# A change to a kernel

A Trainium2 kernel in raw Bass. Each change is traced through the code before it is run; then its result is given, and at the end why.

## The inputs

From the reference program:

~~~python
D_MODEL = 1024
BATCH = 1
SEQ = 256
DEPTH = 1
N_HEADS = 8
HEAD_DIM = 64
N_KV = 2
GQA = N_HEADS // N_KV
CMP_BLOCK = 32
CMP_STRIDE = 16
SLC_BLOCK = 64
N_SLC = 16
WINDOW = 512
Q_BLOCK = 128
SLC_Q_BLOCK = 64
FORCE_SCORE = 1e4
SCALE = 1.0 / math.sqrt(HEAD_DIM)
CONV_WIDTH = D_MODEL
CONV_K = 3
D_FF = 4 * D_MODEL
EPS = 1e-6
NEG_INF = -1e30
QW = N_HEADS * HEAD_DIM
KVW = N_KV * HEAD_DIM
SPLITS = (QW, KVW, KVW, KVW, KVW, KVW, KVW, 3 * N_HEADS,
          CONV_WIDTH, CONV_WIDTH, CONV_WIDTH, D_MODEL, D_MODEL)
PROJ_WIDTH = sum(SPLITS)
SPLIT_POINTS = tuple(int(v) for v in np.cumsum(SPLITS)[:-1])
N_MEM = 256
CONV_CH = D_MODEL
CONV_WIDTH_2 = 31
HEAD_DIM_2 = D_MODEL // N_HEADS
ATTN_W = N_HEADS * HEAD_DIM_2
IDX_HEADS = 8
IDX_DIM = 64
TOPK_MAX = 256
X_HEADS = 4
X_HEAD_DIM = 128
X_W = X_HEADS * X_HEAD_DIM
D_FF_2 = 4 * D_MODEL
IN_SIZES = (CONV_CH, CONV_CH, ATTN_W, ATTN_W, ATTN_W, IDX_HEADS * IDX_DIM, IDX_DIM, IDX_HEADS, D_MODEL, D_MODEL)
def setup_inputs(seed=0):
    out = dict(first_inputs(seed))
    for name, value in second_inputs(seed + 1).items():
        if name != "x":
            out[name + "_2"] = value
    return out
def setup_inputs(seed=0):
    import zlib
    import numpy as np
    out = dict(_drawn_inputs(seed))
    spreads = {}
    factors = {'q_norm_g': 3.203,
     'k_norm_g': 3.974,
     'cmp_pos_k': 8.0,
     'norm_mix_g_2': 5.628,
     'b_gate_2': 8.0,
     'conv_b_2': 6.58,
     'conv_ln_g_2': 8.0,
     'conv_ln_b_2': 8.0,
     'norm_x_g_2': 8.0,
     'norm_mem_g_2': 8.0,
     'norm_ffn_g_2': 11.317,
     'norm_final_g_2': 8.061}
    for name, (base, spread) in spreads.items():
        noise = np.random.default_rng([zlib.crc32(name.encode()), seed]).standard_normal(out[name].shape)
        drawn = base * np.exp(spread * noise) if base else spread * noise
        out[name] = __import__('jax').numpy.asarray(drawn.astype(out[name].dtype))
    for name, factor in factors.items():
        out[name] = (out[name] * factor).astype(out[name].dtype)
    return out
~~~

## The kernel

This version passes the check below. Parts that the changes do not touch are left out, as marked.

~~~python
from contextlib import ExitStack
import numpy as np
import concourse.bass as bass
from concourse import mybir
F32 = mybir.dt.float32
F32R = mybir.dt.float32r
ALU = mybir.AluOpType
ACT = mybir.ActivationFunctionType
AX = mybir.AxisListType
P = 128
D = 1024
UC = 1024
NRAW = 5
NW = 5
EPS = 1e-6
# ... lines 16 to 19 left out
                  ("lng", 8), ("lnb", 8), ("normx", 8), ("normmem", 8), ("normffn", 8), ("qg", 1), ("kg", 3),
                  ("posk", 16), ("posv", 16)):
    PRM[_name] = _n
    _n += _w
NPRM = _n
CS = {"ident": 0, "ones": 128, "dist": 256, "causal": 640, "mhalf": 1024, "end": 1025}
C2 = {"cbias": 0, "cmask": 480, "end": 960}
SEG = ((0, 128), (128, 384))
# ... lines 28 to 33 stand in the diff
def build(nc, A, out):
    ctx = ExitStack()
    with ctx:
        def sb(name, cols, dt=F32):
            return ctx.enter_context(nc.sbuf_tensor(name, [P, cols], dt))
        def sem(name):
            return ctx.enter_context(nc.semaphore(name))
        raw = [sb(f"raw{i}", UC) for i in range(NRAW)]
# ... lines 42 to 44 left out
        ZT = sb("ZT", 8 * 512, F32R)
        OT = sb("OT", 8 * 512, F32R)
        X = sb("X", 2 * D)
# ... lines 48 to 51 left out
        PB = [ctx.enter_context(nc.psum_tensor(f"pb{i}", [P, 512], F32)) for i in range(8)]
# ... lines 53 to 78 left out
        XS = work(W0 + 4096, "XS", 2048)
        MEM = work(W0 + 10480, "MEM", 2048)
        MSQ = work(W0 + 8192, "MSQ", 1024)
# ... lines 82 to 103 left out
        GF = work(W0, "GF", 1024)
# ... lines 105 to 108 left out
        def mhalf(rows, n):
            return CST[0:rows, CS["mhalf"]:CS["mhalf"] + 1].broadcast_to([rows, n])
        def prm(name, i=0, n=1, rows=P):
            return PR[0:rows, PRM[name] + i:PRM[name] + i + n]
        st_end = [0]
        def st(n):
            st_end[0] += n
# ... lines 116 to 121 stand in the diff
        SS, SA, RS = ([st(16), st(4), st(4)] for _ in range(3))
        XR = st(2)
        GG, GE = st(48), st(48)
        ggv = GG.rearrange("p (t b h) -> p t b h", t=2, b=3)
        CM, CSUM, CRI, CGI = st(16), st(16), st(16), st(16)
        KSS, KSA, KRS = st(1)[0:30, :], st(1)[0:30, :], st(1)[0:30, :]
        IM, INM, ISM, IRI, IGI = ([st(2) for _ in range(4)] for _ in range(5))
        M8 = [[st(8), st(8)] for _ in range(2)]
        WI = st(16)
        units = []
        first, count, kind = {}, {}, {}
        order = []
        def group(name, how, w, n0, n=512, kts=8, kt0=0):
            first[name], count[name], kind[name] = len(units), kts // 2, how
# ... lines 136 to 143 left out
        for nm, o in (("c0", 2328), ("x0", 3352), ("c1", 2840), ("x1", 3864), ("b0", 1304), ("b1", 1816)):
# ... lines 145 to 171 left out
        first["b2_ki"], count["b2_ki"], kind["b2_ki"] = len(units), 1, "one"
# ... lines 173 to 203 left out
        tile_at, out_at, bank_of, bank_free = {}, {}, {}, {}
        n_tile, n_out, begin, left = 0, {"a": 0, "d": 0}, 0, [None] * 4
        for name in order:
            end = (unit_done, first[name] + count[name])
# ... lines 208 to 229 left out
        bg_in, gf_in, stored = sem("gate_bias_landed"), sem("final_gain_landed"), sem("stored")
        end_tile, end_x, end_g = sem("end_tile"), sem("end_x"), sem("end_gained")
        end_out = [sem("end_left"), sem("end_right")]
        xr_made = sem("cross_scale_made")
        squares, summed, factor, scaled = sem("squares_summed"), sem("mean_made"), sem("factor_made"), sem("rows_scaled")
# ... lines 235 to 259 left out
        right, h_sq, h_hi, h_lo = sem("right_half_copied"), sem("h_squared"), sem("h_hi_made"), sem("h_lo_made")
# ... lines 261 to 274 left out
        def sync_program(e):
            xv = A["x"].rearrange("o (t p) d -> p (o t) d", p=P)
            memv = A["mem_2"].rearrange("o (t p) d -> p (o t) d", p=P)
            outv = out.rearrange("o (t p) d -> p (o t) d", p=P)
            def load(u):
                parts, nk, n = units[u]
                view = raw[u % NRAW][:, 0:nk * n].rearrange("p (k n) -> p k n", k=nk)
                for src, c0, w in parts:
                    e.dma_start(view[:, :, c0:c0 + w], src).then_inc(raw_in[u % NRAW], 16)
            for t in range(2):
                e.dma_start(X[:, t * D:t * D + D], xv[:, t, :]).then_inc(x_in[t], 16)
# ... lines 286 to 292 left out
            b1, b2, f2 = first["b1_c0"], first["b2_cg0"], first["f2_up0"]
            for u in range(NRAW, NU):
# ... lines 295 to 298 left out
                if u == b1 + 46:
                    e.wait_ge(pv_done, 16)
                    for t in range(2):
                        e.dma_start(MEM[:, t * D:t * D + D], memv[:, t, :]).then_inc(mem_in[t], 16)
                for k, (at, name) in enumerate(((48, "b2_q1"), (58, "b2_gc0"), (62, "b2_gc1"), (66, "b2_ga0"))):
                    if u == b2 + at:
                        e.wait_ge(*out_at[name, 3 if k == 0 else 1])
                        src = A["b_gate_2"][:, 512 * k:512 * k + 512].broadcast_to([P, 512])
                        e.dma_start(BG[:, :], src).then_inc(bg_in, 16)
                if u == f2 + 24:
                    e.wait_ge(xv_done, 4)
                    e.dma_start(GF[:, :], A["norm_final_g_2"].broadcast_to([P, D])).then_inc(gf_in, 16)
# ... lines 311 to 321 stand in the diff
            def turn(o, s):
                n = s.shape[0]
                return e.transpose(o, s, ident[0:n, 0:n])
            def weights(u):
                _, nk, n = units[u]
                e.wait_ge(*((lo, u + 1) if u else (first_k, 2)))
                return (whi[u % NW][:, 0:nk * n].rearrange("p (k n) -> p k n", k=nk),
                        wlo[u % NW][:, 0:nk * n].rearrange("p (k n) -> p k n", k=nk))
# ... lines 330 to 332 left out
            def rows(name, T, ready, *sides):
                last = count[name] - 1
                for q in range(count[name]):
                    u = first[name] + q
                    n = units[u][2]
                    h, l = weights(u)
                    for t, k in ([(t, k) for t in range(2) for k in range(2)] if q == last else
# ... lines 340 to 347 left out
                        o = PB[bank_of[name, t]][:, 0:n]
                        a = kt * 512 + t * P
                        mm(o, T[:, a:a + P], h[:, k, :], kt == 0, False)
                        mm(o, T[:, a:a + P], l[:, k, :], False, False)
                        i = mm(o, T[:, a + 256:a + 256 + P], h[:, k, :], False, q == last and k == 1)
# ... lines 353 to 358 left out
            def cols_pair(name, T, ready, *sides):
                last = count[name] - 1
                for q in range(count[name]):
                    u = first[name] + q
                    h, l = weights(u)
                    for f in range(4):
                        o = PB[bank_of[name, f]]
                        if q == 0:
                            wait_bank(name, f)
                        for k in range(2):
# ... lines 369 to 371 left out
                            mm(o[:, :], h[:, k, f * P:f * P + P], T[:, kt * 512:kt * 512 + 512], kt == 0, False)
                            i = mm(o[:, 0:256], l[:, k, f * P:f * P + P], T[:, kt * 512:kt * 512 + 256],
# ... lines 374 to 380 left out
            def cols(name, T, ready, *sides):
                last = count[name] - 1
                for q in range(count[name] if name != "xq" else 2):
                    u = first[name] + q
                    h, l = weights(u)
                    for f in range(4):
                        o = PB[bank_of[name, f]][:, 0:256]
                        if q == 0:
                            wait_bank(name, f)
                        for k in range(2):
# ... lines 391 to 394 left out
                            mm(o, h[:, k, f * P:f * P + P], T[:, a:a + 256], kt == 0, False)
                            mm(o, h[:, k, f * P:f * P + P], T[:, a + 256:a + 512], False, False)
                            i = mm(o, l[:, k, f * P:f * P + P], T[:, a:a + 256], False, q == last and k == 1)
# ... lines 398 to 483 left out
            def attention1():
                for s in range(STEPS1):
# ... lines 486 to 507 left out
                    if s == 7:
                        e.wait_ge(kct_out, 1)
                        e.wait_ge(qk_out, 4)
                        for t in range(2):
                            for f in range(4):
                                for p in range(2):
                                    r = slice(64 * p, 64 * p + 64)
                                    a = 256 * t + 30 * f
                                    i = mm(PB[7 - p][:, a:a + 30], TT[r, TQ + f, t * P:t * P + P], KCT[r, :],
# ... lines 517 to 528 left out
                    if s in pair_of:
# ... lines 530 to 534 left out
                        for p in range(2):
                            r = slice(64 * p, 64 * p + 64)
                            mm(PB[4 + p][:, 0:128], TT[r, TQ + f, 0:128], TT[r, k, 0:128], True, False)
                        for p in range(2):
                            r = slice(64 * p, 64 * p + 64)
                            mm(PB[4 + p][:, 128:384], TT[r, TQ + f, 128:256], TT[r, k, 0:256], False,
# ... lines 541 to 550 left out
                    if s - 6 in pair_of:
# ... lines 552 to 559 left out
                        for p in range(2):
                            mm(PB[7][64 * p:64 * p + 64, 0:256], QKV[:, 0, v0:v0 + 64], PT[(2 * n + p) % 4][:, 0:256],
                               b == 0, False)
                        for p in range(2):
                            mm(PB[7][64 * p:64 * p + 64, 128:256], QKV[:, 1, v0:v0 + 64],
                               PT[(2 * n + p) % 4][:, 256:384], False, False).then_inc(pv_done, 1)
                        if b == 1:
                            for p in range(2):
                                i = mm(PB[7][64 * p:64 * p + 64, 0:256], KC[0:30, 64:128], PTC[:, 2 * f + p, :],
# ... lines 569 to 571 left out
            def down(tag, c, free):
                for i in range(2):
                    for n in range(2):
                        u = first[f"{tag}_dn{c}_{i}"] + n
                        h, l = weights(u)
                        for k in range(2):
                            kt = 2 * n + k
                            if i == 0:
                                e.wait_ge(h_lo, (32 if tag == "f2" else 0) + 4 * c + kt + 1)
                            for t in range(2):
                                if c == 0 and kt == 0 and free:
                                    e.wait_ge(*free(2 * i + t))
                                o = PB[4 + 2 * i + t][:, :]
                                a = (4 * (c % 2) + kt) * 512 + t * P
                                mm(o, ZT[:, a:a + P], h[:, k, :], c == 0 and kt == 0, False)
                                mm(o, ZT[:, a:a + P], l[:, k, :], False, False)
                                m = mm(o, ZT[:, a + 256:a + 256 + P], h[:, k, :], False, c == 7 and kt == 3)
                                if k == 1 and t == 1:
                                    m.then_inc(unit_done, 1)
# ... lines 591 to 609 stand in the diff
                        cols_pair(f"{tag}_up{c}", XT, t_ready(s), side)
                    if c == 8 and tag == "f2":
                        down_end()
                    elif c:
                        down(tag, c - 1, lambda j: (t_lo, t_at[s, j]))
            def conv_taps():
                for _ in range(10):
                    yield
                for f in range(PE_CONV, 8):
                    e.wait_ge(*out_at[f"b2_ca{f // 4}", f % 4])
                    for k in range(31):
                        n = 31 * (f - PE_CONV) + k
                        e.wait_ge(dg_made, n + 1)
                        mm(PB[f][:, 0:256], DG[:, P * (n % 4):P * (n % 4) + P], U2[:, f, k:k + 256], k == 0,
# ... lines 624 to 626 left out
            def attention2():
                for s in range(45):
# ... lines 629 to 633 left out
                    if s < 8 and s % 2 == 1:
# ... lines 635 to 639 left out
                        halves = [(p, slice(64 * p, 64 * p + 64), (KW, KI)[p][64 * p:64 * p + 64, :]) for p in range(2)]
                        for p, r, k in halves:
                            mm(PB[4 + p][:, 0:128], QI[r, s // 2, 0:128], k[:, 0:128], True, False)
                        for p, r, k in halves:
                            mm(PB[4 + p][:, 128:384], QI[r, s // 2, 128:256], k[:, 0:256], False,
                               True).then_inc(ix_done, 1)
                    h = (s - 24) // 2
                    if s % 2 == 0 and 0 <= h < 8:
                        e.wait_ge(*out_at[f"b2_q{h // 4}", h % 4])
                        e.wait_ge(sc_biased, 16 + h)
                        mm(PB[4][:, 0:128], QT2[:, h, 0:128], KT2[:, h, 0:128], True, False)
                        mm(PB[4][:, 128:384], QT2[:, h, 128:256], KT2[:, h, 0:256], False, True).then_inc(sc_done, 1)
# ... lines 652 to 659 left out
                    if s % 2 == 1 and 0 <= h < 8:
# ... lines 661 to 664 left out
                        mm(o[:, 0:256], V2[:, 0, h * P:h * P + P], PT[h % 4][:, 0:256], True, False)
                        mm(o[:, 128:256], V2[:, 1, h * P:h * P + P], PT[h % 4][:, 256:384], False,
                           True).then_inc(pv_done, 1)
                    yield
            def conv_norm():
                yield
                e.wait_ge(ln_tiles, 1)
                mm(PB[7][:, 0:256], ones, LNS[:, 0, :], True, True).then_inc(ln_sum, 1)
# ... lines 673 to 676 left out
                mm(PB[6][:, 0:256], ones, LNS[:, 1, :], True, True).then_inc(ln_sqs, 1)
                yield
            def busy(n):
                for _ in range(n):
                    mm(PB[3][:, 0:256], DG[:, 0:128], DG[:, 0:256], True, True)
# ... lines 682 to 684 left out
            for t in range(2):
                e.wait_ge(x_in[t], 16)
                for j in range(4):
                    for k in range(2):
                        c = t * D + (2 * j + k) * P
                        i = turn(PB[4 + j][:, k * 256 + t * P:k * 256 + t * P + P], X[:, c:c + P])
# ... lines 691 to 795 left out
        def scalar_program(e):
            n_act = [0]
            def step(i):
                i.then_inc(act_step, 1)
                n_act[0] += 1
            def copy(o, i, scale=1.0):
                return e.activation(o, i, ACT.Copy, scale=scale)
            made = [0]
            def make_hi():
# ... lines 805 to 813 left out
                copy(whi[u % NW][:, 0:c], raw[u % NRAW][:, 0:c]).then_inc(hi, 1)
# ... lines 815 to 826 left out
            def copy_col(name, f, dst):
                e.wait_ge(*tile_at[name, f])
                copy(dst, PB[bank_of[name, f]][:, 0:256]).then_inc(out_a, 1)
# ... lines 830 to 832 left out
            def copy_out(name, t, dst, scale=1.0):
                e.wait_ge(*tile_at[name, t])
                copy(dst, PB[bank_of[name, t]][:, 0:units[first[name]][2]], scale).then_inc(out_a, 1)
            def norm_square(n, src, i, t, dump=None):
                a = t * D + 512 * i
                e.activation(in_xs(i, t) if dump is None else dump, src[:, a:a + 512], ACT.Square,
                             accum_out=NS[n][t, i]).then_inc(squares, 1)
            def in_xs(i, t):
                return XS[:, t * D + 512 * i:t * D + 512 * i + 512]
            def make_t_hi(s, j, T):
# ... lines 843 to 848 left out
                else:
                    d = T[:, 2 * j * 512:(2 * j + 2) * 512].rearrange("p (k h n) -> p k h n", k=2, h=2)
                    copy(d[:, :, 0, :], PB[4 + j][:, :].rearrange("p (k n) -> p k n", k=2)).then_inc(t_hi, 1)
# ... lines 852 to 921 left out
            def sigmoid(G, ready):
                for t in range(2):
                    e.wait_ge(*ready(t))
                    e.activation(G[:, t * D:t * D + D], G[:, t * D:t * D + D], ACT.Sigmoid).then_inc(gate, 1)
            def gates1():
                yield
                for t in range(2):
                    e.wait_ge(*out_at["b1_ga1", t])
                    e.activation(GA[:, t * D:t * D + D], GA[:, t * D:t * D + D], ACT.Sigmoid).then_inc(gate, 1)
                    yield
                for t in range(2):
                    e.wait_ge(*out_at["b1_gb0", t])
                    e.activation(GB[:, t * D:t * D + 512], GB[:, t * D:t * D + 512], ACT.Sigmoid).then_inc(gate, 1)
                yield
            def head_squares(n):
                c0, nh, a = ((0, 8, 0), (768, 2, 1024), (1024, 2, 1280))[n]
                e.wait_ge(*out_at[("b1_q", "b1_kv", "b1_w")[n], 1])
                q = SQ[:, a:a + 128 * nh].rearrange("p (t n) -> p t n", t=2)
                e.activation(q, QKV[:, :, c0:c0 + 64 * nh], ACT.Square).then_inc(q_sq, 1)
            def attention1():
# ... lines 942 to 945 left out
                for s in range(STEPS1):
# ... lines 947 to 953 left out
                    if s == 5:
# ... lines 955 to 957 left out
                        e.activation(KCN[0:30, 0:64], KC[0:30, 0:64], ACT.Square, accum_out=KSS).then_inc(kc_out, 1)
                    if s == 7:
                        e.wait_ge(kc_t, 1)
                        copy(KCT[:, :], PB[7][:, 0:30], prm("kg")).then_inc(kct_out, 1)
# ... lines 962 to 964 left out
                    if 13 <= s < 17:
                        f = s - 13
                        e.wait_ge(pc_t, f + 1)
                        copy(PTC[:, 2 * f:2 * f + 2, :].rearrange("p h n -> p (h n)"), PB[7][0:30, :]).then_inc(pc_out, 1)
# ... lines 969 to 994 left out
            def copy_p(j, base):
# ... lines 996 to 998 left out
                copy(PT[j % 4][:, :], PB[5 if base else 6][:, 0:384]).then_inc(pt_out, 1)
            def make_o_hi(p, bank, done):
                e.wait_ge(*done)
                copy(OT[:, p * 512:p * 512 + 256], PB[bank][:, 0:256]).then_inc(o_hi, 1)
            def make_z_hi(i):
                for f in range(4):
                    ft = 4 * i + f
                    e.wait_ge(*out_at[f"b1_b{i}", f])
                    copy(ZT[:, ft * 512:ft * 512 + 256], UU[i][:, f, 2:258]).then_inc(z_hi, 1)
                    yield
            def up_out(tag, c):
                name = f"{tag}_up{c}"
                n = (32 if tag == "f2" else 0) + 4 * c
                def copy_right(f):
# ... lines 1013 to 1017 left out
                    copy(RT[:, m % 2, :], PB[bank_of[name, f]][:, 256:512]).then_inc(right, 1)
                def make_h_hi(f):
                    a = (4 * (c % 2) + f) * 512
                    e.wait_ge(h_sq, n + f + 1)
                    if f == 0 and c >= 2:
                        e.wait_ge(unit_done, first[f"{tag}_dn{c - 2}_1"] + 2)
                    copy(ZT[:, a:a + 256], HF[:, f, :]).then_inc(h_hi, 1)
# ... lines 1025 to 1037 left out
            def attention2():
                for s in range(45):
                    if s == 1:
                        e.wait_ge(wi_t, 1)
                        copy(WI, PB[5][:, 0:16], 8.0 ** -0.5).then_inc(wi_out, 1)
# ... lines 1043 to 1069 left out
            def conv_norm():
# ... lines 1071 to 1073 left out
                copy(LNM[:, :], PB[7][:, 0:256], 1.0 / D).then_inc(ln_mu, 1)
                yield
                e.wait_ge(ln_sub, 1)
                e.activation(LNQ, YC, ACT.Square).then_inc(ln_sq, 1)
# ... lines 1078 to 1084 left out
                for f in range(8):
# ... lines 1086 to 1088 left out
                    copy(ZT[:, f * 512:f * 512 + 256], YC[:, f, :]).then_inc(z_hi, 1)
                    if f % 2:
                        yield
            def conv_gate(i):
                for f in range(4):
# ... lines 1094 to 1096 left out
                    e.activation(GS[:, f, :], PB[bank_of[f"b2_cg{i}", f]][:, 0:256], ACT.Sigmoid).then_inc(out_a, 1)
# ... lines 1098 to 1103 left out
            for k in range(2):
                e.wait_ge(raw_in[0] if k else first_in, 16)
                copy(whi[0][:, 512 * k:512 * k + 512], raw[0][:, 512 * k:512 * k + 512]).then_inc(
# ... lines 1107 to 1133 left out
            for nm, G in (("ga", GA), ("gb", GB)):
                for i in range(2):
# ... lines 1136 to 1138 left out
                    for t in range(2):
                        g = G[:, t * D + 512 * i:t * D + 512 * i + 512]
                        if nm == "gb" and i:
                            e.wait_ge(*tile_at["b1_gb1", t])
                            e.activation(g, PB[bank_of["b1_gb1", t]][:, :], ACT.Sigmoid).then_inc(out_a, 1)
# ... lines 1144 to 1149 left out
            for i in range(2):
                for t in range(2):
                    e.wait_ge(mem_in[t], 16)
                    norm_square(N_MEM, MEM, i, t, MSQ[:, 512 * i:512 * i + 512] if t == 0 else None)
# ... lines 1154 to 1158 left out
            for i in range(2):
                for t in range(2):
                    e.wait_ge(*out_at[f"f1_dn7_{i}", t])
                    norm_square(N_MIX, X, i, t)
# ... lines 1163 to 1176 left out
            copy(KW[0:72, :], PB[bank_of["b2_ki", 0]][0:72, 0:256]).then_inc(out_a, 1)
# ... lines 1178 to 1215 left out
            def cross_exp(h):
                e.wait_ge(xs_neg, h + 1)
                for t in range(2):
                    i = e.activation(S5[:, h, 256 * t:256 * t + 256], PB[4 + h][:, 256 * t:256 * t + 256], ACT.Exp,
                                     bias=INM[h][:, t:t + 1], scale=XR[:, t:t + 1], accum_out=ISM[h][:, t:t + 1])
                i.then_inc(xs_exp, 1)
            def cross_copy(h):
                e.wait_ge(xp_t, h + 1)
                copy(P5[:, h, :], PB[h][:, :]).then_inc(xp_out, 1)
# ... lines 1225 to 1228 left out
            cross_copy(0)
            cross_exp(3)
            for h in range(1, 4):
                cross_copy(h)
            for h in range(4):
                make_o_hi(h, 4 + h, (xv_done, h + 1))
            run("xo0")
# ... lines 1236 to 1248 stand in the diff
                i.then_inc(dve_step, 1)
                n_dve[0] += 1
            def after_step():
                e.wait_ge(dve_step, n_dve[0])
            made = [0]
            def make_lo():
                u = made[0]
# ... lines 1256 to 1283 left out
            def mean(n, t, sums):
                e.wait_ge(squares, sums)
                step(e.tensor_tensor(NSUM[n][t], NS[n][t, 0], NS[n][t, 1], ALU.add))
                after_step()
                e.tensor_scalar(NMEAN[n][t], NSUM[n][t], 1.0 / D, EPS, ALU.mult, ALU.add).then_inc(summed, 1)
            def norm_rows(n, src, dst):
                for t in range(2):
                    mean(n, t, 4 * n + (2 + 2 * t if n == N_X else 3 + t))
                for i in range(2):
                    for t in range(2):
                        if i == 0:
                            e.wait_ge(factor, 2 * POW[n] + t + 1)
                        c = slice(t * D + 512 * i, t * D + 512 * i + 512)
                        e.tensor_scalar(dst[:, c], src[:, c], NR[n][t], None, ALU.mult).then_inc(scaled, 1)
            def norm_squared_factor(n):
                for t in range(2):
                    e.wait_ge(squares, 4 * n + 3 + t)
                    step(e.tensor_tensor(NSUM[n][t], NS[n][t, 0], NS[n][t, 1], ALU.add))
                    after_step()
                    step(e.tensor_scalar(NMEAN[n][t], NSUM[n][t], 1.0 / D, EPS, ALU.mult, ALU.add))
                    after_step()
                    step(e.reciprocal(NR[n][t], NMEAN[n][t]))
                after_step()
            def make_t_lo(s, j, T):
                e.wait_ge(t_hi, t_at[s, j])
                if s in GAIN:
                    for k in range(2):
                        a = (2 * j + k) * 512
                        e.scalar_tensor_tensor(
                            out=T[:, a + 256:a + 512], in0=PB[4 + j][:, k * 256:k * 256 + 256],
                            scalar=prm(GAIN[s], 2 * j + k), in1=T[:, a:a + 256].bitcast(F32), op0=ALU.mult,
# ... lines 1315 to 1379 left out
            def biased(j, base):
# ... lines 1381 to 1385 left out
                e.scalar_tensor_tensor(out=SM[b][:, :], in0=PB[4 if base else 4 + j % 2][:, 0:384], scalar=pre,
                                       in1=distb if base == 0 else SC[:, :], op0=ALU.mult,
                                       op1=ALU.add).then_inc(sc_biased, 1)
# ... lines 1389 to 1393 left out
                e.tensor_scalar(INM[b], IM[b], -post, None, ALU.mult).then_inc(sc_max, 1)
            def factors(j, base):
# ... lines 1396 to 1399 left out
                else:
                    step(e.reciprocal(IRI[b], ISM[b]))
                    after_step()
                    e.tensor_tensor(IGI[b], IRI[b], ggv[:, :, 1 + head_of(j)[1], head_of(j)[0]], ALU.mult).then_inc(sc_ri, 1)
# ... lines 1404 to 1407 left out
            def head_mean(n):
# ... lines 1409 to 1413 left out
                e.tensor_scalar(SA[n], SS[n], 1.0 / 64, EPS, ALU.mult, ALU.add).then_inc(q_mean, 1)
            def head_scale(n):
                c0, nh = ((0, 8), (768, 2), (1024, 2))[n]
                e.wait_ge(q_rs, n + 1)
                for t in range(2):
                    v = QKV[:, t, c0:c0 + 64 * nh].rearrange("p (h d) -> p h d", d=64)
                    r = RS[n][:, t * nh:t * nh + nh].unsqueeze(2)
                    if n:
                        a = 256 + 256 * n
                        e.tensor_tensor(KD[:, t, a:a + 256].rearrange("p (h q d) -> p h q d", q=2, d=64),
                                        v.unsqueeze(2).broadcast_to([P, 2, 2, 64]),
                                        r.unsqueeze(3).broadcast_to([P, 2, 2, 64]), ALU.mult).then_inc(q_scaled, 1)
                    else:
                        e.tensor_tensor(v, v, r.broadcast_to([P, nh, 64]), ALU.mult).then_inc(q_scaled, 1)
            def attention1():
# ... lines 1429 to 1432 left out
                for s in range(STEPS1):
# ... lines 1434 to 1447 left out
                    if s == 5:
                        e.wait_ge(kc_out, 1)
                        e.tensor_scalar(KSA, KSS, 1.0 / 64, EPS, ALU.mult, ALU.add).then_inc(kc_mean, 1)
                    if s == 6:
                        e.wait_ge(kc_rs, 1)
                        e.tensor_scalar(KCN[0:30, :].rearrange("p (q d) -> p q d", q=2),
                                        KC[0:30, 0:64].unsqueeze(1).broadcast_to([30, 2, 64]), KRS, None,
                                        ALU.mult).then_inc(kc_scaled, 1)
# ... lines 1456 to 1471 left out
                    if s == 10:
# ... lines 1473 to 1485 left out
                        e.tensor_tensor(pcv, pcv, along(CGI), ALU.mult).then_inc(cs_p, 1)
# ... lines 1487 to 1511 left out
            def col_product(name, f, dst, other):
                e.wait_ge(*tile_at[name, f])
                e.tensor_tensor(dst, PB[bank_of[name, f]][:, 0:256], other, ALU.mult).then_inc(out_d, 1)
            def make_z_lo(i, f):
                ft = 4 * i + f
                e.wait_ge(z_hi, ft + 1)
                e.tensor_tensor(ZT[:, ft * 512 + 256:ft * 512 + 512], UU[i][:, f, 2:258],
                                ZT[:, ft * 512:ft * 512 + 256].bitcast(F32), ALU.subtract).then_inc(z_lo, 1)
            def times(name, G, i, ready):
                for t in range(2):
# ... lines 1522 to 1524 left out
                    e.tensor_tensor(g, PB[bank_of[name, t]][:, :], g, ALU.mult).then_inc(out_d, 1)
            def plus(name, G, i, other):
                for t in range(2):
                    a = t * D + 512 * i
                    e.wait_ge(*out_at[name, t])
                    e.tensor_tensor(G[:, a:a + 512], G[:, a:a + 512], other[:, a:a + 512], ALU.add).then_inc(mixed, 1)
            def add_x(name, i):
                for t in range(2):
                    m = X[:, t * D + 512 * i:t * D + 512 * i + 512]
                    e.wait_ge(*tile_at[name, t])
                    e.tensor_tensor(m, m, PB[bank_of[name, t]][:, :], ALU.add).then_inc(out_d, 1)
            def add_x_scaled(name, i, n, t):
                m = X[:, t * D + 512 * i:t * D + 512 * i + 512]
                return e.scalar_tensor_tensor(out=m, in0=PB[bank_of[name, t]][:, :], scalar=NR[n][t], in1=m,
                                              op0=ALU.mult, op1=ALU.add)
            def gate_made(n):
                return lambda t: (gate, n + t + 1)
            def up_out(tag, c):
                name = f"{tag}_up{c}"
                n = (32 if tag == "f2" else 0) + 4 * c
                def make_h_lo(f):
                    a = (4 * (c % 2) + f) * 512
                    e.wait_ge(h_hi, n + f + 1)
                    e.tensor_tensor(ZT[:, a + 256:a + 512], HF[:, f, :], ZT[:, a:a + 256].bitcast(F32),
                                    ALU.subtract).then_inc(h_lo, 1)
                for f in range(4):
                    m = n + f
                    if m >= 4:
                        e.wait_ge(h_lo, m - 3)
                    e.wait_ge(right, m + 1)
                    e.tensor_tensor(HF[:, f, :], PB[bank_of[name, f]][:, 0:256], RT[:, m % 2, :],
                                    ALU.add).then_inc(out_d, 1)
                    e.wait_ge(*out_at[name, f])
                    e.scalar_tensor_tensor(out=HF[:, f, :], in0=HF[:, f, :], scalar=0.0, in1=HF[:, f, :],
                                           op0=ALU.max, op1=ALU.mult).then_inc(h_sq, 1)
# ... lines 1560 to 1572 left out
            def attention2():
                for s in range(45):
                    for h in (s - 3, s - 2) if s % 2 == 1 and 3 <= s < 10 else ():
# ... lines 1576 to 1578 left out
                        for t, (c0, c1) in enumerate(SEG):
                            if h:
                                e.wait_ge(ix_sum, 2 * h - 1 + t)
                            e.scalar_tensor_tensor(out=SC[:, c0:c1], in0=SM[h % 4][:, c0:c1],
                                                   scalar=WI[:, 8 * t + h:8 * t + h + 1],
                                                   in1=(SC if h else causal)[:, c0:c1], op0=ALU.mult,
                                                   op1=ALU.add).then_inc(ix_sum, 1)
# ... lines 1586 to 1598 left out
                    if s == 18:
# ... lines 1600 to 1602 left out
                        e.tensor_tensor(SC[:, :], SC[:, :], causal, ALU.add).then_inc(sel_made, 1)
# ... lines 1604 to 1636 left out
            def conv_out(f):
                e.wait_ge(cv_done, 31 * (f - PE_CONV) + 31)
                e.tensor_scalar(YC[:, f, :], PB[f][:, 0:256], prm("convb2", f), None, ALU.add).then_inc(cv_out, 1)
            def conv_norm():
# ... lines 1641 to 1643 left out
                e.tensor_reduce(LNS[:, 0, :], YC.rearrange("p f n -> p n f"), AX.X, ALU.add).then_inc(ln_tiles, 1)
# ... lines 1645 to 1652 left out
                e.tensor_reduce(LNS[:, 1, :], LNQ.rearrange("p f n -> p n f"), AX.X, ALU.add).then_inc(ln_tiles, 1)
# ... lines 1654 to 1656 left out
                e.tensor_scalar(LNV[:, 0:256], PB[6][:, 0:256], 1.0 / D, EPS, ALU.mult, ALU.add).then_inc(ln_var, 1)
# ... lines 1658 to 1661 left out
                e.tensor_tensor(YC, YC, LNV[:, 256:512].unsqueeze(1).broadcast_to([P, 8, 256]),
                                ALU.mult).then_inc(ln_norm, 1)
                yield
                for f in range(8):
                    e.wait_ge(z_hi, 8 + f + 1)
                    e.tensor_tensor(ZT[:, f * 512 + 256:f * 512 + 512], YC[:, f, :],
                                    ZT[:, f * 512:f * 512 + 256].bitcast(F32), ALU.subtract).then_inc(z_lo, 1)
                    if f % 2:
                        yield
            def gate_out(k, name, G, i):
                for t in range(2):
                    e.wait_ge(*tile_at[name, t])
                    e.wait_ge(bg_in, 16 * k + 16)
                    e.tensor_tensor(G[:, t * D + 512 * i:t * D + 512 * i + 512], PB[bank_of[name, t]][:, :], BG[:, :],
                                    ALU.add).then_inc(out_d, 1)
# ... lines 1677 to 1742 left out
            for i in range(2):
                for t in range(2):
                    e.wait_ge(*tile_at[f"f1_dn7_{i}", t])
                    add_x_scaled(f"f1_dn7_{i}", i, N_2, t).then_inc(out_d, 1)
            norm_rows(N_MIX, X, XS)
# ... lines 1748 to 1751 left out
            step(e.memset(U2[:, :, 0:30], 0.0))
# ... lines 1753 to 1789 left out
            def cross_query(f):
                e.wait_ge(*tile_at["xq", f])
                e.tensor_copy(QX[:, f, :], PB[bank_of["xq", f]][:, 0:256]).then_inc(out_d, 1)
            def cross_max(h):
                e.wait_ge(xs_done, h + 1)
                step(e.tensor_reduce(IM[h], PB[4 + h][:, :].rearrange("p (t n) -> p t n", t=2), AX.X, ALU.max))
                after_step()
                e.scalar_tensor_tensor(out=INM[h], in0=IM[h], scalar=-1.0, in1=XR, op0=ALU.mult,
                                       op1=ALU.mult).then_inc(xs_neg, 1)
            def cross_scale(h):
                e.wait_ge(xs_exp, h + 1)
                step(e.reciprocal(IRI[h], ISM[h]))
                after_step()
                for t in range(2):
                    s = S5[:, h, 256 * t:256 * t + 256]
                    i = e.tensor_scalar(s, s, IRI[h][:, t:t + 1], None, ALU.mult)
# ... lines 1806 to 1823 left out
            cross_scale(3)
            for h in range(4):
                make_o_lo(h, 12 + h, 4 + h)
            run("xo0")
            add_x("xo0", 0)
            side = turn_ffn()
            run("xo1", side)
# ... lines 1831 to 1852 stand in the diff
                return e.tensor_tensor(dst, src, mhalf(rows, n), ALU.pow)
            def norm(n):
                for t in range(2):
                    e.wait_ge(summed, 2 * POW[n] + t + 1)
                    power(NR[n][t], NMEAN[n][t], P, 1).then_inc(factor, 1)
            norm(N_X)
            for n, w in enumerate((16, 4, 4)):
# ... lines 1860 to 1869 left out
            for n in (N_MEM, N_MIX, N_XA, N_END):
# ... lines 1871 to 1887 left out
def constants():
# ... lines 1889 to 1893 left out
    for c0, t, n in ((0, 0, 128), (128, 1, 256)):
        d = (q + P * t - k[:, :n]).astype(np.float32)
        c[:, CS["dist"] + c0:CS["dist"] + c0 + n] = np.where(d >= 0, -d, -1e33)
        c[:, CS["causal"] + c0:CS["causal"] + c0 + n] = np.where(d >= 0, 0, NEG)
# ... lines 1898 to 1909 left out
def kernel(**inputs):
    import concourse.bacc as bacc
    from concourse.bass_utils import run_bass_kernel_spmd
    I = {k: np.asarray(v) for k, v in inputs.items()}
# ... lines 1914 to 1916 left out
    for name, key in (("norm1", "norm1_g"), ("norm2", "norm2_g"), ("convw", "conv_w"), ("normmix", "norm_mix_g_2"),
                      ("convw2", "conv_w_2"), ("convb2", "conv_b_2"), ("lng", "conv_ln_g_2"), ("lnb", "conv_ln_b_2"),
                      ("normx", "norm_x_g_2"), ("normmem", "norm_mem_g_2"), ("normffn", "norm_ffn_g_2")):
        v = tiles(I[key].reshape(-1, D))
# ... lines 1921 to 1929 left out
    arrays = {"params": params, "consts": c, "consts2": c2, "wcmp": wcmp, "x": I["x"], "mem_2": I["mem_2"],
              "b_gate_2": I["b_gate_2"], "norm_final_g_2": I["norm_final_g_2"].reshape(1, D)}
# ... lines 1932 to 1942 left out
~~~

## The check

Each version is built for the chip and then run in the instruction-level simulator with its race detector on. The run must end, and the outputs must be finite and agree with the reference within bounds. A version can fail by a data race, a semaphore race, a deadlock, NaN or inf, wrong values, a read of memory that it has not written, or a refusal by the build. The simulator fills memory that was never written with NaN and refuses most reads of bytes that still belong to an earlier tile.

## Change 1, to the kernel above

~~~diff
--- before.py
+++ after.py
@@ -28,6 +28,7 @@
 N_X, N_MEM, N_2, N_MIX, N_XA, N_FFN, N_END = range(7)
 T_X0, T_X, T_M1, T_MEM, T_2, T_MIX, T_M2, T_XA, T_FFN = range(9)
 POW = {n: i for i, n in enumerate((N_X, N_MEM, N_MIX, N_XA, N_END))}
+END_PARTS = (((0, 1, 0, 512), (1, 1, 512, 1024)), ((0, 2, 0, 320), (1, 2, 640, 1024), (0, 3, 320, 640)))
 SCALED = {n: i for i, n in enumerate((N_X, N_MEM, N_MIX))}
 GAIN = {T_X0: "norm1", T_X: "norm1", T_MEM: "normmem", T_2: "norm2", T_MIX: "normmix", T_XA: "normx", T_FFN: "normffn"}
 PE_CONV = 6
@@ -116,6 +117,7 @@
             assert st_end[0] <= 800
             return ST[:, st_end[0] - n:st_end[0]]
         NS = [{(t, i): st(1) for t in range(2) for i in range(2)} for _ in range(7)]
+        NLAST = st(1)
         NSUM = [[st(1) for t in range(2)] for _ in range(7)]
         NMEAN = [[st(1) for t in range(2)] for _ in range(7)]
         NR = [[st(1) for t in range(2)] for _ in range(7)]
@@ -311,11 +313,10 @@
                 e.wait_ge(lo, u - NRAW + 1)
                 load(u)
             for t in range(2):
-                for i in range(2):
-                    a = 512 * i
-                    e.wait_ge(end_out[i], t + 1)
-                    e.dma_start(outv[:, t, a:a + 512], XS[:, t * D + a:t * D + a + 512]).then_inc(stored, 16)
-            e.wait_ge(stored, 64)
+                for i, n, a, b in END_PARTS[t]:
+                    e.wait_ge(end_out[i], n)
+                    e.dma_start(outv[:, t, a:b], XS[:, t * D + a:t * D + b]).then_inc(stored, 16)
+            e.wait_ge(stored, 80)
         def tensor_program(e):
             def mm(o, l, r, start, stop):
                 return e.matmul(o, l, r, start=start, stop=stop, skip_group_check=True)
@@ -591,19 +592,18 @@
                                 elif c == 7 and kt == 3:
                                     m.then_inc(tile_done, 1)
             def down_end():
-                for t in range(2):
-                    for i in range(2):
-                        for n in range(2):
-                            h, l = weights(first[f"f2_dn7_{i}"] + n)
-                            for k in range(2):
-                                kt = 2 * n + k
-                                if t == 0 and i == 0:
-                                    e.wait_ge(h_lo, 60 + kt + 1)
-                                o, a = PB[4 + 2 * i + t][:, :], (4 + kt) * 512 + t * P
-                                mm(o, ZT[:, a:a + P], h[:, k, :], False, False)
-                                mm(o, ZT[:, a:a + P], l[:, k, :], False, False)
-                                m = mm(o, ZT[:, a + 256:a + 256 + P], h[:, k, :], False, kt == 3)
-                        m.then_inc(end_tile, 1)
+                for t, i, c0, c1 in ((0, 0, 0, 512), (0, 1, 0, 512), (1, 0, 0, 512), (1, 1, 0, 256), (1, 1, 256, 512)):
+                    for n in range(2):
+                        h, l = weights(first[f"f2_dn7_{i}"] + n)
+                        for k in range(2):
+                            kt = 2 * n + k
+                            if t == 0 and i == 0:
+                                e.wait_ge(h_lo, 60 + kt + 1)
+                            o, a = PB[0 if c0 else 4 + 2 * i + t][:, c0:c1], (4 + kt) * 512 + t * P
+                            mm(o, ZT[:, a:a + P], h[:, k, c0:c1], c0 > 0 and kt == 0, False)
+                            mm(o, ZT[:, a:a + P], l[:, k, c0:c1], False, False)
+                            m = mm(o, ZT[:, a + 256:a + 256 + P], h[:, k, c0:c1], False, kt == 3)
+                    m.then_inc(end_tile, 1)
             def ffn(tag, s, side):
                 for c in range(9):
                     if c < 8:
@@ -1236,13 +1236,23 @@
             side = turn_ffn()
             run("xo1", side)
             ffn("f2", side)
-            for t in range(2):
-                for i in range(2):
-                    e.wait_ge(end_x, 2 * t + i + 1)
-                    norm_square(N_END, X, i, t, MSQ[:, 512 * i:512 * i + 512])
+            def end_scale(t):
                 e.wait_ge(end_g, t + 1)
                 e.wait_ge(factor, 2 * POW[N_END] + t + 1)
-                copy(XS[:, t * D + 512:t * D + D], XS[:, t * D + 512:t * D + D], NR[N_END][t]).then_inc(end_out[1], 1)
+                (i, n, a, b), = (p for p in END_PARTS[t] if p[0] == 1)
+                copy(XS[:, t * D + a:t * D + b], XS[:, t * D + a:t * D + b], NR[N_END][t]).then_inc(end_out[1], 1)
+            for i in range(2):
+                e.wait_ge(end_x, i + 1)
+                norm_square(N_END, X, i, 0, MSQ[:, 512 * i:512 * i + 512])
+            end_scale(0)
+            e.wait_ge(end_x, 3)
+            norm_square(N_END, X, 0, 1, MSQ[:, 0:512])
+            for j, acc in ((0, NS[N_END][1, 1]), (1, NLAST)):
+                a = D + 512 + 256 * j
+                e.wait_ge(end_x, 4 + j)
+                e.activation(MSQ[:, 512 + 256 * j:768 + 256 * j], X[:, a:a + 256], ACT.Square,
+                             accum_out=acc).then_inc(squares, 1)
+            end_scale(1)
         def vector_program(e):
             n_dve = [0]
             def step(i):
@@ -1831,22 +1841,41 @@
             add_x("xo1", 1)
             ffn("f2", side)
             e.wait_ge(gf_in, 16)
-            for t in range(2):
-                for i in range(2):
-                    e.wait_ge(end_tile, 2 * t + i + 1)
-                    add_x_scaled(f"f2_dn7_{i}", i, N_FFN, t).then_inc(end_x, 1)
-                for i in range(2):
-                    a = t * D + 512 * i
-                    e.wait_ge(end_x, 2 * t + i + 1)
-                    m = e.tensor_tensor(XS[:, a:a + 512], X[:, a:a + 512], GF[:, 512 * i:512 * i + 512], ALU.mult)
-                    if i:
-                        m.then_inc(end_g, 1)
-                    else:
-                        step(m)
-                mean(N_END, t, 4 * N_END + 2 + 2 * t)
+            def end_add(n, t, a, b, bank):
+                c = slice(t * D + a, t * D + b)
+                e.wait_ge(end_tile, n)
+                e.scalar_tensor_tensor(out=X[:, c], in0=PB[bank][:, a % 512:(b - 1) % 512 + 1],
+                                       scalar=NR[N_FFN][t], in1=X[:, c], op0=ALU.mult, op1=ALU.add).then_inc(end_x, 1)
+            def end_gain(n, t, a, b):
+                c = slice(t * D + a, t * D + b)
+                e.wait_ge(end_x, n)
+                return e.scalar_tensor_tensor(out=XS[:, c], in0=X[:, c], scalar=float(D) ** 0.5, in1=GF[:, a:b],
+                                              op0=ALU.mult, op1=ALU.mult)
+            def end_out_rows(t):
                 e.wait_ge(factor, 2 * POW[N_END] + t + 1)
-                h = XS[:, t * D:t * D + 512]
-                e.tensor_scalar(h, h, NR[N_END][t], None, ALU.mult).then_inc(end_out[0], 1)
+                for i, n, a, b in END_PARTS[t]:
+                    if i == 0:
+                        h = XS[:, t * D + a:t * D + b]
+                        e.tensor_scalar(h, h, NR[N_END][t], None, ALU.mult).then_inc(end_out[0], 1)
+            end_add(1, 0, 0, 512, 4)
+            end_add(2, 0, 512, 1024, 6)
+            step(end_gain(1, 0, 0, 512))
+            end_gain(2, 0, 512, 1024).then_inc(end_g, 1)
+            e.wait_ge(squares, 4 * N_END + 2)
+            e.tensor_scalar(NMEAN[N_END][0], NS[N_END][0, 0], NS[N_END][0, 1], D * EPS, ALU.add, ALU.add).then_inc(summed, 1)
+            end_out_rows(0)
+            end_add(3, 1, 0, 512, 5)
+            step(end_gain(3, 1, 0, 512))
+            end_add(4, 1, 512, 1024, 7)
+            step(end_gain(4, 1, 512, 768))
+            end_add(5, 1, 768, 1024, 0)
+            e.wait_ge(squares, 4 * N_END + 4)
+            step(e.tensor_tensor(NSUM[N_END][1], NS[N_END][1, 0], NS[N_END][1, 1], ALU.add))
+            end_gain(5, 1, 768, 1024).then_inc(end_g, 1)
+            after_step()
+            e.wait_ge(squares, 4 * N_END + 5)
+            e.tensor_scalar(NMEAN[N_END][1], NSUM[N_END][1], NLAST, D * EPS, ALU.add, ALU.add).then_inc(summed, 1)
+            end_out_rows(1)
         def pool_program(e):
             e.wait_ge(cst_in, 16)
             def power(dst, src, rows, n):
~~~

### Trace

1. Hunks in order.
 - END_PARTS: (i, count, a, b) output pieces for t=0 and t=1.
 - NLAST: one more ST column.
 - Sync: five stores gated by `end_out[0]`/`end_out[1]`; final wait on `stored` 64 becomes 80.
 - `down_end`: five tiles instead of four. The last, (1, 1, 256, 512), goes to PB[0].
 - Vector: `end_add`, `end_gain`, `end_out_rows` replace the loop and its `mean` calls. Semaphores: `end_tile`, `end_x`, `end_g`, `squares`, `summed`, `factor`, `dve_step`.

2. ST space. The printed `st` calls give NS 28, NLAST 1, NSUM/NMEAN/NR 42, SS/SA/RS 72, XR 2, GG/GE 96, CM group 64, K group 3, IM group 40, M8 32, WI 16. That is 396, well under `assert st_end[0] <= 800`.

3. `down_end` tiles. (0,0) uses bank 4, (0,1) bank 6, (1,0) bank 5, (1,1,0,256) bank 7 columns 0:256, and the last uses bank 0 columns 256:512. `end_tile` reaches 1 to 5. For c0=0, start is `c0 > 0 and kt == 0` = False, so these add to chunks 0..6. For c0=256, start is True only at n=0, k=0 on the first of three matmuls, so bank 0 receives chunk 7 alone, freshly started. The Trainium skill on PSUM says `first_mm` clears bits for its own bank only, so bank 7 keeps its bits.

4. Does the right quarter of t=1 lose chunks 0..6, or chunk 7? `end_add(4, 1, 512, 1024, 7)` slices PB[7][:, 0:512], from 512%512=0 and 1023%512+1=512. Its left half is complete and its right half holds chunks 0..6. `end_add(5, 1, 768, 1024, 0)` slices PB[0][:, 256:512], which is chunk 7. Both are multiplied by NR[N_FFN][1] and added to X, so the sum is complete. The right half of bank 7 never gets stop=True; `skip_group_check=True` is set, and the PSUM page says a synchronised read in the middle of a group is allowed.

5. Is bank 0 free when the last tile starts? Its last users can be f2_up7's readers: scalar's `copy_right` and the vector HF add, which waits `right`. The chain from there is HF add, `h_sq`, `h_hi`, `h_lo`. The tensor queue waits `h_lo` at 60+kt+1, thus 64 at kt=3 of tile 1. All four up7 tiles have been read by then, well before bank 0 is written.

6. Bank conflicts during the tail. The vector reads bank 4 after `end_tile` 1, 6 after 2, 5 after 3, 7 after 4, 0 after 5. The tensor engine has then left each bank for good. In particular the full-width read of bank 7 overlaps only writes to bank 0.

7. Weights. `weights(...)` waits on `lo`, monotone. The four dn7 units sit in four of the five slots and no later unit overwrites them; the fifth tile rereads f2_dn7_1. `h[:, k, 256:512]` lies inside a 512-wide unit.

8. Same-engine read after write on X[:, D+768:2D]: `end_add` 4 writes it, `end_add` 5 reads it. The Trainium skill on VectorE warns that a drain is not a fence. Between them `end_gain(4, 1, 512, 768)` runs `e.wait_ge(end_x, 4)`, which is `end_add` 4's completion. Ordered. Scalar's read of X[:, D+512:D+768] after `end_x` 4 is disjoint from `end_add` 5's write.

9. `squares`. Six earlier norms give 24. Scalar then adds 25 and 26 (t=0), 27 (t=1 left), 28 into NS[1,1], 29 into NLAST. Vector waits are 26, 28 and 29, each matching what is read. All increments come from one in-order engine. MSQ[0:512] is rewritten for t=1 after `end_scale(0)`, whose `factor` wait follows from `squares` 26, so both earlier dump writes are complete.

10. Arithmetic. NMEAN is now the sum plus D*EPS; pow -0.5 gives the old factor divided by sqrt(D). `end_gain` multiplies by `float(D) ** 0.5` = 32. They cancel, for t=0 (two partials) and t=1 (three).

11. The removed `mean` call held an `after_step`. For t=0, `step(end_gain(1, 0, 0, 512))` writes XS[:, 0:512] and `end_out_rows(0)` rewrites it with no `dve_step` wait. Is that a race? In between, the vector waits `factor`, raised by the pool's `power` after `summed`, which the later vector tensor_scalar raises on completion. The skill calls the VectorE queue strict FIFO and says the next op does not start until the pipe empties, so completion of that tensor_scalar lies behind `end_gain` 1, and two DVE ops intervene. The same kind of coverage is visible in `cross_exp`, where only the last of two activations increments `xs_exp` while both results are consumed. The wait on `factor` therefore orders this rewrite.

12. t=1 pieces. `after_step()` follows the steps of gain 3, gain 4 and NSUM, so NSUM is ready for NMEAN, and XS 0:768 is settled before `end_out_rows(1)` touches 0:320 and 320:640. Scalar takes 640:1024, with 640:768 from gain 4 and 768:1024 from gain 5. It waits `end_g` 2 (gain 5) and `factor`, which descends from the tensor_scalar issued after `after_step`, covering gain 4. The pieces are disjoint and cover 0:1024.

13. Sync counts. `end_out[0]` becomes 1, then 2 (0:320), then 3 (320:640); `end_out[1]` becomes 1, then 2. END_PARTS waits are 1, 1, 2, 2, 3, each matching its slice. Five stores of 16 give 80, and only the full total is awaited.

14. Deadlock. Vector needs `squares` 26, which needs `end_x` 2, already issued. `factor` 9 needs `summed` 9 (POW[N_END]=4). `squares` 28 needs scalar past `end_scale(0)`, which needs `end_g` 1 and `factor` 9, both already produced, plus `end_x` 4. `squares` 29 needs `end_x` 5, issued earlier. No cycle appears; the tensor queue waits on none of these.

15. Operands. Each `end_add` takes one PSUM input plus an SBUF one. The NMEAN ops take a [P,1] pointer and an immediate. `end_gain` reads GF[:, a:b] within 1024, after `gf_in`. Scalar's generator unpack yields exactly one entry per t. All are legal.

16. Weighing. No fault was found. The riskiest access is `end_out_rows(0)` on XS[:, 0:512] without `after_step`; it is closed by `e.wait_ge(factor, 2 * POW[N_END] + t + 1)` through the later tensor_scalar. Next is the split sum over banks 7 and 0, closed by `end_add(5, 1, 768, 1024, 0)`. The forecast is a pass; the remaining doubt is how the detector treats step 11.

Verdict before the run: it passes the check (chance of passing: 88 in 100).

### Result

The version passed the check. It also gave the right result on a Trainium2 chip.

## Why change 1 passed

A near version failed with a data race:

~~~text
PsumBankConflict: PSUM bank conflict (core 0): DVE READ(pb7) and the earlier PE WRITE(pb7) both use PSUM bank 7, partitions 0-31, and nothing orders them: the earlier instruction is PE instruction #5241 and engine DVE is only synchronized with PE instructions through #5229.
Prior Instruction I-7248 :  PE Matmult out=[dt.float32@pb7_set+256:[[512, 128], [1, 256]]] in=[dt.float32r@whi0_set+768:[[1024, 128], [1, 256]], dt.float32r@ZT_set+3968:[[4096, 128], [1, 128]]] start_tensor_calc=False stop_tensor_calc=True tile_size=(128, 128) tile_position=(0, 0)  update:S[end_tile]++1
[cut]
~~~

From that version to this one (the hunks that bear on the fault; one other is left out):

~~~diff
--- before.py
+++ after.py
@@ -600,6 +600,6 @@
                             if t == 0 and i == 0:
                                 e.wait_ge(h_lo, 60 + kt + 1)
-                            o, a = PB[4 + 2 * i + t][:, c0:c1], (4 + kt) * 512 + t * P
-                            mm(o, ZT[:, a:a + P], h[:, k, c0:c1], False, False)
+                            o, a = PB[0 if c0 else 4 + 2 * i + t][:, c0:c1], (4 + kt) * 512 + t * P
+                            mm(o, ZT[:, a:a + P], h[:, k, c0:c1], c0 > 0 and kt == 0, False)
                             mm(o, ZT[:, a:a + P], l[:, k, c0:c1], False, False)
                             m = mm(o, ZT[:, a + 256:a + 256 + P], h[:, k, c0:c1], False, kt == 3)
@@ -1842,8 +1842,8 @@
             ffn("f2", side)
             e.wait_ge(gf_in, 16)
-            def end_add(n, t, a, b):
-                c, i = slice(t * D + a, t * D + b), a // 512
+            def end_add(n, t, a, b, bank):
+                c = slice(t * D + a, t * D + b)
                 e.wait_ge(end_tile, n)
-                e.scalar_tensor_tensor(out=X[:, c], in0=PB[bank_of[f"f2_dn7_{i}", t]][:, a - 512 * i:b - 512 * i],
+                e.scalar_tensor_tensor(out=X[:, c], in0=PB[bank][:, a % 512:(b - 1) % 512 + 1],
                                        scalar=NR[N_FFN][t], in1=X[:, c], op0=ALU.mult, op1=ALU.add).then_inc(end_x, 1)
             def end_gain(n, t, a, b):
@@ -1865,9 +1865,9 @@
             e.tensor_scalar(NMEAN[N_END][0], NS[N_END][0, 0], NS[N_END][0, 1], D * EPS, ALU.add, ALU.add).then_inc(summed, 1)
             end_out_rows(0)
-            end_add(3, 1, 0, 512)
+            end_add(3, 1, 0, 512, 5)
             step(end_gain(3, 1, 0, 512))
-            end_add(4, 1, 512, 768)
+            end_add(4, 1, 512, 1024, 7)
             step(end_gain(4, 1, 512, 768))
-            end_add(5, 1, 768, 1024)
+            end_add(5, 1, 768, 1024, 0)
             e.wait_ge(squares, 4 * N_END + 4)
             step(e.tensor_tensor(NSUM[N_END][1], NS[N_END][1, 0], NS[N_END][1, 1], ALU.add))
~~~

The risk was the fifth tile, the second half of row tile 1's right columns. `end_add(4, …)` reads bank 7 once `end_tile` reaches 4, while the tensor engine may already be on that fifth tile.

The near version kept the tile in bank 7. Its message names DVE READ(pb7) against a PE write at `pb7_set+256` that increments `end_tile`. DVE was synchronized through PE #5229 and the write is #5241. The twelve instructions from #5230 to #5241 match the fifth tile's matmuls (4 kt × 3), so `end_tile` 4 did not cover them. Disjoint columns do not help. The PSUM page says a collision is per bank and quadrant, and that the chip raises an error rather than arbitrating.

Here `PB[0 if c0 else 4 + 2 * i + t]` sends the tile to bank 0, so PE has left bank 7 for good when `end_tile` is 4.

The move splits one sum over two banks. `c0 > 0 and kt == 0` starts bank 0 fresh with chunk 7 alone. `end_add(4, 1, 512, 1024, 7)` takes all of bank 7, whose right half holds chunks 0 to 6. `end_add(5, 1, 768, 1024, 0)` adds the rest, scaled by the same `NR[N_FFN][1]`. Between them, `end_gain` waits for `end_x` 4, which orders their shared X columns.

The trace in hindsight. The forecast was right. Step 6 decided it: the full-width read of bank 7 overlaps only writes to bank 0. Steps 4 and 8 close the split sum and its read after write. Step 11 cites that the next op waits for an empty pipe but omits that page's exception for an op that is not held. The page's direct support is that one intervening DVE op removes a stale read, and two intervene. The pass settles the detector doubt left in step 16, and the reported chip run gave the right result. Step 5 (banks of `f2_up7`) and step 7 (no later unit overwrites the weights) rest partly on left-out lines.

To carry over. When a matmul tile is split so that a reader can start on its first part, check that the remaining matmuls write another PSUM bank (or at least another quadrant), since disjoint columns of one bank and quadrant still collide when nothing orders the two engines. If the partial sum is then split over two banks, check the start flag and that both parts are added with the same scale.
